# A change to a kernel

A Trainium2 kernel in Tile. Each change is traced through the code before it is run; then its result is given, and at the end why.

## The inputs

From the reference program:

~~~python
D_MODEL = 2048
BATCH = 1
SEQ = 256
DEPTH = 1
MEM_LEN = 256
RMS_EPS = 1e-6
MLSTM_HEADS = 4
MLSTM_WIDTH = D_MODEL // 2
MLSTM_V_DIM = MLSTM_WIDTH // MLSTM_HEADS
MLSTM_QK_DIM = MLSTM_V_DIM // 2
MLSTM_QK_WIDTH = MLSTM_HEADS * MLSTM_QK_DIM
MLSTM_CHUNK = 64
GATE_SOFTCAP = 15.0
RWKV_WIDTH = D_MODEL // 2
RWKV_HEAD = 64
RWKV_HEADS = RWKV_WIDTH // RWKV_HEAD
RWKV_DECAY_RANK = 64
RWKV_A_RANK = 64
RWKV_GATE_RANK = 160
RWKV_GN_EPS = 64e-5
MLSTM_COLS = (MLSTM_QK_WIDTH, MLSTM_QK_WIDTH, MLSTM_WIDTH, MLSTM_WIDTH, MLSTM_HEADS, MLSTM_HEADS)
RWKV_COLS = (RWKV_WIDTH, RWKV_WIDTH, RWKV_WIDTH, RWKV_DECAY_RANK, RWKV_A_RANK, RWKV_GATE_RANK)
MLSTM_TOTAL = sum(MLSTM_COLS)
RWKV_TOTAL = sum(RWKV_COLS)
GATE_TOTAL = 2 * D_MODEL
IN_COLS = MLSTM_TOTAL + RWKV_TOTAL + GATE_TOTAL
XATTN_HEADS = 4
XATTN_HEAD_DIM = 128
XATTN_WIDTH = XATTN_HEADS * XATTN_HEAD_DIM
D_FF = 4 * D_MODEL
CONV_WIDTH = 3
kernel_name = "hybrid_mlstm_rwkv7_gated_xattn_convffn"
~~~

The reference program's inputs, by name, type and shape:

~~~text
x: float32 [1, 256, 2048]
mem: float32 [1, 256, 2048]
mix_pre_norm: float32 [1, 2048]
w_in: float32 [1, 2048, 10536]
mlstm_b_i: float32 [1, 4]
mlstm_b_f: float32 [1, 4]
mlstm_head_norm: float32 [1, 1024]
rwkv_mu: float32 [1, 3360]
rwkv_w0: float32 [1, 1024]
rwkv_w_up: float32 [1, 64, 1024]
rwkv_a0: float32 [1, 1024]
rwkv_a_up: float32 [1, 64, 1024]
rwkv_g_up: float32 [1, 160, 1024]
rwkv_k_k: float32 [1, 1024]
rwkv_k_a: float32 [1, 1024]
rwkv_r_k: float32 [1, 16, 64]
rwkv_ln_g: float32 [1, 1024]
rwkv_ln_b: float32 [1, 1024]
w_branch_a: float32 [1, 1024, 2048]
w_branch_b: float32 [1, 1024, 2048]
w_mix_out: float32 [1, 2048, 2048]
mix_post_norm: float32 [1, 2048]
xattn_pre_norm: float32 [1, 2048]
mem_norm: float32 [1, 2048]
xattn_wq: float32 [1, 2048, 512]
xattn_wkv: float32 [1, 2048, 1024]
xattn_wo: float32 [1, 512, 2048]
xattn_post_norm: float32 [1, 2048]
ffn_pre_norm: float32 [1, 2048]
ffn_w_up: float32 [1, 2048, 16384]
ffn_conv_w: float32 [1, 3, 16384]
ffn_conv_b: float32 [1, 16384]
ffn_w_down: float32 [1, 8192, 2048]
ffn_post_norm: float32 [1, 2048]
~~~

## The kernel

This version passes the check below. Parts that the changes do not touch are left out, as marked.

~~~python
import math
from contextlib import ExitStack
import numpy as np
import concourse.bass as bass
import concourse.tile as tile
from concourse import mybir
F32 = mybir.dt.float32
F32R = mybir.dt.float32r
AF = mybir.ActivationFunctionType
ALU = mybir.AluOpType
AX = mybir.AxisListType
P = 128
D = 2048
S = 256
# ... lines 15 to 40 left out
        self.eng, self.fixed, self.per, self.spent = eng, fixed, per, 0.0
# ... lines 42 to 71 left out
    def add(self, gen, chain=0, phase=0, back=False, ahead_of=None, free=False):
# ... lines 73 to 96 left out
        for _ in range(n):
# ... lines 98 to 113 left out
def _layer(ctx, tc, nc, d, dbg):
# ... lines 115 to 118 left out
    wp = ctx.enter_context(tc.tile_pool(name="wp", bufs=4))
    mp = ctx.enter_context(tc.tile_pool(name="mp", bufs=1))
    pp = ctx.enter_context(tc.tile_pool(name="pp", bufs=4, space=bass.MemoryType.PSUM))
    def U(name, shape=None, dt=F32):
        return mp.tile(shape or [P, 8, S], dt, tag="U", bufs=7, name=name)
    def T2(name, shape=None, dt=F32):
        return mp.tile(shape or [P, 2, S], dt, tag="T2", bufs=6, name=name)
    def big(name, shape=None, dt=F32):
        return mp.tile(shape or [P, KD, S], dt, tag="big", bufs=2, name=name)
    def hT(name):
        return mp.tile([P, KD, S], F32R, tag="hT", bufs=2, name=name)
    def C(name, tag, shape=None, dt=F32):
        return mp.tile(shape or [P, S], dt, tag=tag, bufs=1, name=name)
    def small(name, shape, bufs=2):
        return mp.tile(shape, F32, tag="sm_" + name, bufs=bufs, name=name)
    def acc(name, shape=None):
        return pp.tile(shape or [P, 512], F32, tag="acc", bufs=4, name=name)
    def aux(name, shape=None):
        return pp.tile(shape or [P, 512], F32, tag="aux", bufs=4, name=name)
    def mm(out, lhsT, rhs, start=True, stop=True):
        pe.matmul(out, lhsT, rhs, start=start, stop=stop, skip_group_check=True)
    def keep_warm(n):
        q = aux("warm", [P, P])
        for _ in range(n):
# ... lines 143 to 151 left out
    def ccol(n, w, o=0):
        return con[:, CC[n] + o:CC[n] + o + w]
    ident = ccol("id", 128)
    E2 = [slice(0, 64), slice(64, 128)]
# ... lines 156 to 185 left out
    def bc(ap, n):
        return ap.unsqueeze(1).broadcast_to((ap.shape[0], n, ap.shape[1]))
# ... lines 188 to 263 left out
    def block(kind, srcs, xs, evac, before=None, cols=512, pool_=None, pre=None, bankwise=False, tail=0):
        blocks.append(dict(kind=kind, srcs=srcs, xs=xs, evac=evac, before=before, cols=cols,
                           pool=pool_ or acc, pre=pre, task=None, bankwise=bankwise, tail=tail))
# ... lines 267 to 269 left out
    class Feed:
        def __init__(self, order):
# ... lines 272 to 274 left out
            self.sm = [big(f"w0{i}", [P, 4, 2, 512]) for i in range(2)]
        def begin(self):
            r = self.raw[0] = self.sm[0][:, 0]
# ... lines 278 to 283 left out
        def dma(self, upto):
            while self.nd <= min(upto, len(self.src) - 1):
                s = self.src[self.nd]
                if self.nd < 8:
                    r = self.sm[self.nd // 4][:, self.nd % 4]
                else:
                    r = wp.tile(list(s.shape), F32, tag="raw", bufs=4, name="raw")
# ... lines 291 to 302 left out
        def hi(self, upto):
            while self.ns <= min(upto, len(self.src) - 1):
# ... lines 305 to 307 left out
                nc.scalar.copy(wh, r)
                self.st[self.ns] = [wh, None]
                self.ns += 1
        def first(self):
            r, wh, wl = self.raw.pop(0), self.staged("wh", self.src[0], 0), self.staged("wl", self.src[0], 0)
            nc.vector.tensor_copy(wh[:, 0], r[:, 0])
            for kj in range(2):
                x_split(0, kj)
                if kj:
                    nc.scalar.copy(wh[:, 1], r[:, 1])
# ... lines 318 to 320 left out
        def early(self, i):
            r = self.raw.pop(i)
            wh, wl = self.staged("wh", r, i), self.staged("wl", r, i)
            nc.vector.tensor_copy(wh, r)
            nc.vector.tensor_sub(wl, r, wh)
            self.st[i] = [wh, wl]
            self.ns, self.nl = i + 1, i + 1
# ... lines 328 to 350 left out
    def visits():
        out = []
        for b in blocks:
            n = len(b["srcs"])
            if b is xv:
                out.append((b, 0, 2))
            elif b is xq_:
                out += [(b, 0, n), (xv, 2, len(xv["srcs"]))]
            elif b is entry[0]:
                out += [(v, c, c + 1) for c in range(n) for v in entry]
            elif b is not entry[1]:
                out.append((b, 0, n))
        return out
    def run():
# ... lines 365 to 372 left out
        for b, c0, c1 in order:
            if c0 == 0:
# ... lines 375 to 380 left out
                for _ in range(n):
                    if b["pool"] is acc:
                        if len(ring) >= 4:
                            side.need(ring[-4]["task"])
                        ring.append(b)
                    o = b["pool"](b["kind"], [P, 2, S] if b["kind"] == "fm" or b is xv else None)
                    b["banks"].append(o[:, 0:b["cols"]] if b["cols"] < 512 else o)
                if b["bankwise"]:
                    b["apart"] = aux("fm", [P, S])
# ... lines 390 to 396 left out
            for ci, s in enumerate(srcs):
# ... lines 398 to 401 left out
                if twin and b is entry[0]:
                    feed.early(i + 2)
# ... lines 404 to 410 left out
                for kj in range(s.shape[1]):
                    xh, xl = b["xs"](k) if kj else ahead
                    first, last = k == 0, k == nk - 1
                    if b["kind"] == "fm":
                        steps = []
                        for m in range(nm):
                            o = banks[m // 2][:, m % 2]
                            a, c = wh[:, kj, m * P:(m + 1) * P], wl[:, kj, m * P:(m + 1) * P]
                            steps.append([(o, a, xh, first and m % 2 == 0, False), (o, c, xh, False, last),
# ... lines 420 to 425 left out
                        elif entry and b is entry[0] and k < 4:
                            steps = [[v[0] for v in steps], [v[1] for v in steps], [v[2] for v in steps]]
                        elif b is blocks[0] and k < 4:
# ... lines 429 to 434 left out
                    elif b is xv:
# ... lines 436 to 449 left out
            if nt:
# ... lines 451 to 453 left out
                for s in tail:
                    w = feed.st.pop(i)
                    for kj in range(s.shape[1]):
                        steps.append((w[0][:, kj], w[1][:, kj]) + tuple(ahead[len(steps)]))
# ... lines 458 to 492 left out
            if end:
                b["task"] = side.add(b["evac"](banks))
                if b is xq_ or b is xk:
                    side.need(b["task"])
                pend.append(b["task"])
# ... lines 498 to 528 left out
    M, tasks = {}, {}
    flip = [0]
    def PR():
        flip[0] += 1
        if flip[0] % 2:
            M["pr"] = C("pr", "bg1", [P, 2, 2, S])
        return M["pr"][:, 1 - flip[0] % 2]
    def shiftmix(out, pr, mi, rows=slice(0, P)):
        act.activation(out[rows], pr[rows], AF.Copy, scale=om[rows, mi:mi + 1])
        dve.scalar_tensor_tensor(out[rows, 1:S], pr[rows, 0:S - 1], pcol("mu", mi)[rows], out[rows, 1:S],
                                 op0=ALU.mult, op1=ALU.add)
    def statistic():
        dve.tensor_scalar(om, pcol("mu", 0, 27), -1.0, 1.0, op0=ALU.mult, op1=ALU.add)
        dve.tensor_scalar(oka, pcol("ka", 0, 8), -1.0, 1.0, op0=ALU.mult, op1=ALU.add)
# ... lines 543 to 545 left out
        yield from st0.finish(3)
    def sm_evac(ps):
        s1, s2 = T2("smw"), C("smr", "mt1", [P, 2, 96])
# ... lines 549 to 554 left out
        for _ in range(3):
            yield
        pr, p2 = aux("smT", [P, 2, S]), aux("smT", [P, S])
# ... lines 558 to 562 left out
        wa, gl = C("wa", "m0"), T2("gl")
# ... lines 564 to 568 left out
        R = [T2("rows") for _ in range(4)]
        M["rows"] = R
        tasks["gates"] = side.add(gates(), chain=1)
        act.copy(R[0][0:4, 0], p2[32:36])
        act.copy(R[0][0:4, 1], p2[64:68])
# ... lines 574 to 576 left out
    def sm_rest(wa, gl0, gl1):
        hid = [C("xw", "mt1", dt=F32R), C("xa", "mt0", dt=F32R)]
        uh, ul = U("uh", [P, 2, 1024], F32R), C("ul", "au0", [P, 1024], F32R)
        for i, h in enumerate(hid):
            act.copy(h[E2[i]], wa[E2[i]])
            dve.tensor_sub(h[E2[1 - i]], wa[E2[i]], h[E2[i]])
            act.copy(uh[E2[i], i], up[E2[i]])
            yield
            act.copy(uh[E2[1 - i], i], up[E2[i]])
            if i == 0:
                ud = C("ud", "au1", [P, 1024], F32R)
                nc.scalar.copy(ud, up)
                dve.spent += 1135.0
# ... lines 590 to 592 left out
        outs = [("lw", "w0"), ("at", "a0")]
        for name, bias in outs:
            M[name] = U(name)
        for _ in range(4):
            yield
        for p2 in range(4):
            qs = [aux("zwa", [P, 2, S]) for _ in range(2)]
            cs = [slice((p2 * 2 + j) * P, (p2 * 2 + j + 1) * P) for j in range(2)]
            for i in range(2):
                for j in range(2):
                    mm(qs[i][:, j], uh[:, i, cs[j]], hid[i], start=(j == 0), stop=False)
            for j in range(2):
                for i in range(2):
                    mm(qs[i][:, j], ul[E2[i], cs[j]], hid[i][E2[i]], start=False)
            for i, (name, bias) in enumerate(outs):
                for j in range(2):
                    p = p2 * 2 + j
                    act.activation(M[name][:, p], qs[i][:, j], AF.Sigmoid, bias=pcol(bias, p))
# ... lines 611 to 620 left out
    def gates():
        act.copy(id4, con[0:4, 0:4])
# ... lines 623 to 631 left out
        dve.tensor_scalar(R[0], R[0], CAP, None, op0=ALU.mult)
# ... lines 633 to 638 left out
        dve.scalar_tensor_tensor(R[4], R[4], -1.0, R[5], op0=ALU.mult, op1=ALU.add)
        yield
        dve.tensor_tensor_scan(R[5], seg[0:4], R[4], 0.0, op0=ALU.mult, op1=ALU.add)
        dve.tensor_scalar(R[2], seg[0:4], 1.0, 1e30, op0=ALU.subtract, op1=ALU.mult)
# ... lines 643 to 662 left out
        for dq in (1, 2, 3):
            for c in range(4):
                if c < dq:
                    dve.tensor_scalar(csr[dq][:, c], cl4[:, c], wsum[:, c, dq:dq + 1], None, op0=ALU.add)
                elif c < 2 * (dq // 2) + 2:
                    pool.tensor_copy(csr[dq][:, c], cl4[:, c])
            yield
        for _ in range(4):
            yield
        fl = lambda v: v.rearrange("p c t -> p (c t)")
        q8 = aux("gcol", [P, 8, 4])
# ... lines 674 to 679 left out
        pw = U("pw", [P, 4, 384])
        M["pw"] = pw
        g2 = T2("g2", dt=F32R)
        split(g2[0:4, 0], g2[0:4, 1], R[6])
        for _ in range(4):
            yield
        qs = [aux("gbc", [P, 2, S]) for _ in range(2)]
        for h2, q in enumerate(qs):
            for j in range(2):
                sel = id4[:, h2 * 2 + j:h2 * 2 + j + 1].broadcast_to((4, P))
                mm(q[:, j], sel, g2[0:4, 0], stop=False)
                mm(q[:, j], sel, g2[0:4, 1], start=False)
        for h2, q in enumerate(qs):
# ... lines 693 to 701 left out
        for o in (0, 256):
            for e in range(2):
                v = pw[E2[e], :, o + e * 64:o + e * 64 + 64]
                dve.tensor_mul(v, v, bc(ccol("im", 64)[E2[e]], 4))
            pool.memset(pw[E2[1], :, o:o + 64], 0.0)
        yield
    pce = cp.tile([P, 8, 4], F32, name="pce")
    def r_evac(hf):
        def gen(ps):
            if hf == 0:
                yield from statistic()
                M["rr"] = U("rr")
            for g in range(2):
                pr = PR()
                dve.tensor_mul(pr, ps[g], bc(st0.rb, 2))
                yield
                for j in range(2):
                    p = hf * 4 + g * 2 + j
                    shiftmix(M["rr"][:, p], pr[:, j], p)
                yield
        return gen
    def k_evac(hf):
        def gen(ps):
            if hf == 0:
                M["KR"] = big("KR", [P, 8, 4, 2, 64])
                M["BK"] = big("BK", [P, 8, 4, 2, 64])
            kr = M["BK"].rearrange("p a c s t -> p a (c s t)")
            for g in range(2):
                pr = PR()
                dve.tensor_mul(pr, ps[g], bc(st0.rb, 2))
# ... lines 732 to 741 left out
    def k_group(p0):
        yield from side.patience(tasks["smr"], 60)
        KR, BK, at, lw, rr = M["KR"], M["BK"], M["at"], M["lw"], M["rr"]
        ss = slice(p0, p0 + 2)
        yield from side.patience(tasks["gates"], 60)
        if p0 == 0:
            tables("natural_log_exp_and_others")
        if p0 % 4:
            kt = U("kt", [P, 4, 2, S])
            k2, kk, nr, ep = (kt[:, i] for i in range(4))
        else:
            kt = [C("kt", f"au{i}", [P, 2, 2, S]) for i in range(2)]
            k2, kk, nr, ep = (kt[i // 2][:, i % 2] for i in range(4))
        kr = BK.rearrange("p a c s t -> p a (c s t)")[:, ss, 0:S]
        f8 = lambda v: v.rearrange("p a (c t) -> p (a c) t", c=4)
        KR8, BK8 = (v[:, ss].rearrange("p a c s t -> p (a c) s t") for v in (KR, BK))
        cum = lw[:, ss]
        for j in range(2):
            dve.tensor_tensor_scan(cum[:, j], seg, cum[:, j], 0.0, op0=ALU.mult, op1=ALU.add)
# ... lines 761 to 763 left out
        q = yield from head_sums("ssk", nr)
# ... lines 765 to 770 left out
        for j in range(2):
            act.activation(k2[:, j], at[:, p0 + j], AF.Identity, scale=pcol("ka", p0 + j), bias=oka[:, p0 + j:p0 + j + 1])
        dve.tensor_mul(kk, kk, nr)
        dve.tensor_mul(KR8[:, :, 1], f8(rr[:, ss]), f8(ep))
        dve.scalar_tensor_tensor(KR8[:, :, 0, 1:64], f8(kk)[:, :, 1:64], -1.0, f8(ep)[:, :, 0:63],
                                 op0=ALU.mult, op1=ALU.mult)
        dve.tensor_scalar(KR8[:, :, 0, 0], f8(kk)[:, :, 0], -1.0, None, op0=ALU.mult)
        pool.tensor_copy(pce[:, ss], ep.rearrange("p a (c t) -> p a c t", c=4)[:, :, :, 63])
        dve.tensor_mul(k2, kr, k2)
        yield
        act.activation(nr, cum, AF.Exp, scale=-DECAY)
        dve.tensor_mul(kk, kk, at[:, ss])
        yield
        for e in range(2):
            dve.tensor_mul(BK8[E2[e], :, e], f8(kk)[E2[e]], f8(nr)[E2[e]])
            dve.tensor_mul(BK8[E2[e], :, 1 - e], f8(k2)[E2[e]], f8(nr)[E2[e]])
        yield
        for j in range(2):
            dve.scalar_tensor_tensor(rr[:, p0 + j], rr[:, p0 + j], pcol("rk", p0 + j), k2[:, j], op0=ALU.mult, op1=ALU.mult)
        yield
    def head_sums(name, v):
        h, l = T2("hsh", dt=F32R), T2("hsl", dt=F32R)
        yield
        split(h, l, v)
        for _ in range(4):
            yield
        q = aux(name, [P, 2, S])
        for j in range(2):
            mm(q[:, j], bones, h[:, j], stop=False)
            mm(q[:, j], bones, l[:, j], start=False)
        return q
    def inverses():
        yield from side.patience(tasks["k"], 60)
        KR, BK = M["KR"], M["BK"]
        flat = lambda v: v.rearrange("p a b -> p (a b)")
        sm = ccol("sm", 64)
        comp = C("comp", "bg0", [P, 32, 32])
# ... lines 808 to 824 stand in the diff
                    for e in range(2):
                        mm(qs[hf][e][:, j], flat(BK[E2[e], hf * 4 + j, c]), flat(KR[E2[e], hf * 4 + j, c]))
            for hf in range(2):
                for e in range(2):
                    nc.scalar.copy(gr[hf][:, e], qs[hf][e][:, :, 64:128])
                    nc.vector.tensor_mul(ab[hf][:, e], qs[hf][e][:, :, 0:64], bc(sm, 4))
            if c == 0:
                yield
            for hf in range(2):
# ... lines 834 to 840 stand in the diff
                dve.spent += 900.0
                yield
        yield from paced(gram(0))
        yield from paced(gram(1))
        yield from paced(gram(2))
# ... lines 846 to 860 stand in the diff
        tmp = C("tmp", "bg0", [P, 1024])
        for j in range(31):
            n = 31 - j, j + 1
            o = tmp[:, 0:n[0] * n[1]].rearrange("p (r i) -> p r i", r=n[0])
            dve.tensor_tensor(o, A[:, j + 1:32, j].unsqueeze(2).broadcast_to((P,) + n),
                              L[:, j, 0:j + 1].unsqueeze(1).broadcast_to((P,) + n), op=ALU.mult)
            dve.tensor_add(L[:, j + 1:32, 0:j + 1], L[:, j + 1:32, 0:j + 1], o)
            if j % 2:
                yield
        dve.spent += 1135.0
        yield
        nc.vector.transpose(flat(M["cmt"][:, 0]), L.rearrange("p c i -> p i c"))
        M["m0"] = C("m", "m0", [P, 2, 4, 32])
        for hf in range(2):
            nc.vector.tensor_copy(M["m0"][:, hf], M["cmt"][:, 0, :, hf * 4:hf * 4 + 4].rearrange("p s j -> p j s"))
        dve.transpose(flat(M["cmt"][:, 1]), flat(L))
        M["inv"] = True
        start_rwkv()
        yield
    def start_rwkv():
        if M.get("inv") and ("v", 0) in M and ("v", 1) in M and "r" not in tasks:
            tasks["r"] = side.add(rwkv(), chain=GAP, phase=5)
    def v_evac(hf):
        def gen(ps):
            if hf == 0:
                M["vT"], M["vt"] = U("vT"), U("vt", [P, 2, 1024])
            for g in range(2):
                p0 = hf * 4 + g * 2
                pr = PR()
                dve.tensor_mul(pr, ps[g], bc(st0.rb, 2))
# ... lines 891 to 894 left out
            for _ in range(4):
                yield
            qs = [aux("vt", [P, 4, 128]) for _ in range(2)]
            for t in range(2):
                for j in range(4):
                    pe.transpose(qs[t][:, j], M["vT"][:, hf * 4 + j, t * P:(t + 1) * P], ident)
            for t in range(2):
                act.copy(M["vt"][:, t, hf * 512:(hf + 1) * 512], qs[t])
# ... lines 903 to 905 left out
            tasks["bon", hf] = side.add(bonus(hf), back=True, ahead_of=tasks["inv"])
        return gen
    def bonus(hf):
        yield from side.patience(tasks["k"], 60)
        M["bv"] = M["vT"]
        for g in range(2):
            p0 = hf * 4 + g * 2
            q = yield from head_sums("bon", M["rr"][:, p0:p0 + 2])
            dve.tensor_mul(M["bv"][:, p0:p0 + 2], q, M["vT"][:, p0:p0 + 2])
            yield
    T = [cp.tile([P, 4, 64], F32, name=f"T{hf}") for hf in range(2)]
    GAP = 3
    def rwkv():
        KR, BK, vt, cmt = M["KR"], M["BK"], M["vt"], M["cmt"]
        sm, im = ccol("sm", 64), ccol("im", 64)
        flat = lambda ap: ap.rearrange("p a t -> p (a t)")
        bd = bc(ccol("bd", 64), 4).rearrange("p j (b s) -> p j b s", b=2)
        H = range(2)
        heads = [(hf, j, e) for hf in H for j in range(4) for e in H]
        bg = C("bg", "bg0", [P, 2, 512])
        bkt = [bg[:, hf].rearrange("p (j t) -> p j t", j=4) for hf in H]
        gr = M["gr"]
        ab, uv = M["ab"], [v[:, 1] for v in M["au"]]
        m0, m1 = M["m0"], C("m", "m1", [P, 2, 4, 32])
# ... lines 930 to 954 stand in the diff
        def inverse(c, hf, k):
            return cmt[:, k, :, c * 8 + hf * 4:c * 8 + hf * 4 + 4].rearrange("p s j -> p j s")
        def diagonal(c):
            for hf in H:
                dve.tensor_copy(m0[:, hf], inverse(c, hf, 0))
        def transposed(c):
            for hf in H:
                dve.tensor_mul(mt[hf].rearrange("p j (b s) -> p j b s", b=2),
                               inverse(c, hf, 1).unsqueeze(2).broadcast_to((P, 4, 2, 32)), bd)
        def values(c):
            for hf in H:
                v = vt[E2[c % 2], c // 2, hf * 512:(hf + 1) * 512].rearrange("p (j e v) -> p e j v", j=4, e=2)
                for e in H:
                    act.copy(uv[hf][E2[1 - e], e], v[:, e])
        def carried(c):
            for hf in H:
                for e in H:
                    act.copy(ab[c][hf][E2[e], e], KR[E2[e], hf * 4:hf * 4 + 4, c, 0])
                    act.copy(uv[hf][E2[e], e], T[hf][E2[e]])
        def quarter(name, c, js, more):
            q = aux(name, [P, 512])
            if more:
                turn(q[:, 256:512].rearrange("p (j t) -> p j t", j=2), c, 1, js)
            return q, q[:, 0:256].rearrange("p (h j s) -> p h j s", h=2, j=4)
        def level1(c, q, v, more):
            for hf, j, e in heads:
                mm(v[quart[1][e], hf, j], ab[c][hf][quart[0][e], e, j, 32:64], m0[quart[0][e], hf, j])
            def evac():
                act.copy(m1[quart[1][0]], v[quart[1][0]])
                dve.tensor_copy(m1[quart[1][1]], v[quart[1][1]])
                if more:
                    act.copy(flat(bkt[1][:, 0:2]), q[:, 256:512])
            return evac
        dve.spent += 350.0
        transposed(0)
        values(0)
        yield
        level1(0, *quarter("lv1", 0, (0, 1), True), True)()
        yield
        for c in range(4):
            more = c < 3
            if c % 2 == 0:
                ysb = [C(f"ysb{hf}", f"ysb{hf}", [P, 8, 64]) for hf in H]
            q, v = quarter("lv2", c, (2, 3), more)
            x = aux("X", [P, 2, 4, 64])
            for hf, j, e in heads:
                r = slice(0, P) if c else E2[1 - e]
# ... lines 1002 to 1008 stand in the diff
                for e in H:
                    r = quart[0][e]
                    dve.tensor_copy(mt[hf][r, :, 32:64], v[r, hf])
                    act.copy(uv[hf][E2[e], e], x[E2[e], hf])
            if more:
                act.copy(flat(bkt[1][:, 2:4]), q[:, 256:512])
            for f in ev:
                f()
            yield
            if more:
                diagonal(c + 1)
            yield
            if c == 2:
                yield from turned(0, ysb_done)
                yield
            q = aux("U", [P, 2, 4, 64])
            ev = []
# ... lines 1026 to 1032 stand in the diff
                act.copy(uv[hf][E2[0], 0], q[E2[0], hf])
                dve.tensor_copy(uv[hf][E2[1], 1], q[E2[1], hf])
            if more:
                act.copy(bkt[0], qb)
            for f in ev:
                f()
            yield
            if more:
                transposed(c + 1)
            yield
            if more:
                lv1 = quarter("lv1", c + 1, (0, 1), c + 1 < 3)
                q = aux("Tn", [P, 2, 4, 64])
                for hf, j, e in heads:
# ... lines 1047 to 1053 stand in the diff
            f = level1(c + 1, *lv1, c + 1 < 3) if more else None
            if more:
                for hf in H:
                    pcb = pce[:, hf * 4:hf * 4 + 4, c].unsqueeze(2).broadcast_to((P, 4, 64))
                    if c:
                        dve.tensor_add(T[hf], T[hf], q[:, hf])
                        dve.tensor_mul(T[hf], T[hf], pcb)
                    else:
                        dve.tensor_mul(T[hf], q[:, hf], pcb)
            cr = E2[c % 2]
            for hf in H:
# ... lines 1065 to 1074 stand in the diff
            if more:
                values(c + 1)
                yield
                carried(c + 1)
            yield
            if c % 2:
                ysb_done = ysb
                yield from norm(ysb, [gr[hf][1].rearrange("p e j t -> p (e j) t") for hf in H])
        yield from turned(1, ysb)
        tasks["hb"] = side.add(hb_split(), back=True)
    def norm(ysb, sqs):
        for hf, y in enumerate(ysb):
            mean = small("gm", [P, 8])
            dve.tensor_reduce(mean, y, axis=AX.X, op=ALU.add)
            dve.tensor_scalar(mean, mean, -1.0 / 64, None, op0=ALU.mult)
            dve.tensor_add(y, y, mean.unsqueeze(2).broadcast_to((P, 8, 64)))
            act.activation(sqs[hf], y, AF.Square)
            yield
        rs = []
        for hf in range(2):
            var = small("gv", [P, 8])
            dve.tensor_reduce(var, sqs[hf], axis=AX.X, op=ALU.add)
            rs.append(small("gr", [P, 8]))
            rstd_of(rs[hf], var, 64, GN_EPS)
        yield
        for hf, y in enumerate(ysb):
            dve.tensor_mul(y, y, rs[hf].unsqueeze(2).broadcast_to((P, 8, 64)))
        yield
    def turned(tt, ysb):
        for hf in range(2):
            side.need(tasks["bon", hf])
        qs = [aux("yT", [P, 4, 128]) for _ in range(2)]
        for hf, y in enumerate(ysb):
            for j in range(4):
                pe.transpose(qs[hf][:, j], y[:, j * 2:j * 2 + 2].rearrange("p a b -> p (a b)"), ident)
        for hf in range(2):
            for j in range(4):
                p = hf * 4 + j
                o = M["bv"][:, p, tt * P:(tt + 1) * P]
                dve.scalar_tensor_tensor(o, qs[hf][:, j], pcol("lng", p), o, op0=ALU.mult, op1=ALU.add)
        yield
    def q_evac(i):
        def gen(ps):
            if i == 0:
                yield from side.patience(tasks["k"], 12)
                M["qk"] = U("qk")
            qk = M["qk"]
            for g in range(2):
                o = qk[:, i * 4 + g * 2:i * 4 + g * 2 + 2]
                if i == 0:
                    dve.tensor_mul(o, ps[g], bc(st0.rb, 2))
                else:
                    dve.scalar_tensor_tensor(o, ps[g], 128 ** -0.5, bc(st0.rb, 2), op0=ALU.mult, op1=ALU.mult)
                yield
            if i == 1:
                side.need(tasks["gates"])
                for h2 in range(2):
                    qs = [aux("sc", [P, 384]) for _ in range(2)]
                    for h in (h2 * 2, h2 * 2 + 1):
                        for jt in range(2):
                            mm(qs[h % 2][:, jt * 256:jt * 256 + 256 - jt * 128], qk[:, 4 + h, jt * 128:(jt + 1) * 128],
                               qk[:, h, jt * 128:256])
                    for h in (h2 * 2, h2 * 2 + 1):
                        dve.tensor_mul(M["pw"][:, h], M["pw"][:, h], qs[h % 2])
                    yield
        return gen
    def vm_evac(n):
        def gen(ps):
            if n == 0:
                M["vm"] = U("vm", [P, 2, 1024])
# ... lines 1145 to 1148 left out
    def o_evac(n):
        def gen(ps):
            if n == 0:
                side.need(tasks["bon", 1])
                M["so"] = U("so", [P, 2, 1024])
# ... lines 1154 to 1162 left out
    def mlstm():
        pw, vm, so = M["pw"], M["vm"], M["so"]
        M["pws"] = T2("pws")
        dve.tensor_add(M["pws"].rearrange("p a b -> p (a b)").rearrange("p (h q) -> p h q", h=4),
                        pw[:, :, 128:256], pw[:, :, 256:384])
        for t in range(2):
            js = [0] if t == 0 else [0, 1]
            qd = aux("den", [P, 4])
# ... lines 1171 to 1175 left out
            qn = [aux("num", [P, 2, 256]) for _ in range(2)]
# ... lines 1177 to 1186 left out
            for h in range(4):
                if h % 2 == 0:
                    jk = T2("jk")
# ... lines 1190 to 1194 left out
            for h in range(4):
                o = so[:, t, h * 256:(h + 1) * 256]
                dve.scalar_tensor_tensor(o, qn[h // 2][:, h % 2], r[:, h:h + 1], o, op0=ALU.mult, op1=ALU.mult)
            yield
        ha = [U(f"ha{i}", dt=F32R) for i in range(2)]
        M["ha"] = ha
        for k4 in range(2):
            qs = [aux("haT", [P, 2, S]) for _ in range(2)]
            for j in range(4):
                for t in range(2):
                    k = k4 * 4 + j
                    pe.transpose(qs[j // 2][:, j % 2, t * P:(t + 1) * P], so[:, t, k * P:(k + 1) * P], ident)
            for j in range(4):
                k = k4 * 4 + j
                split_gain(ha[0][:, k], ha[1][:, k], qs[j // 2][:, j % 2], pcol("hn", k))
            yield
    def hb_split():
        need_ha()
        gl0, gl1 = M["gl"]
        gup = [C("gup", f"au{i}", [P, 2, 512]) for i in range(2)]
# ... lines 1215 to 1217 left out
        hb = [U(f"hb{i}", dt=F32R) for i in range(2)]
        M["hb"] = hb
        gs, g3 = T2("gs", dt=F32R), C("g3", "m0", dt=F32R)
        split(gs[:, 0], gs[:, 1], gl0)
        act.copy(g3[0:32], gl1[0:32])
        dve.tensor_sub(g3[32:64], gl1[0:32], g3[0:32])
        act.copy(g3[64:96], gl1[0:32])
        yield
        yield
        for p2 in range(4):
            if p2 % 2 == 0:
                w = gup[p2 // 2]
                wh, wl = C("gwh", "bg0", [P, 2, 512], F32R), C("gwl", "bg1", [P, 512], F32R)
                split(wh[:, 0], wl, w[:, 0])
                act.copy(wh[0:32, 1], w[0:32, 1])
                dve.tensor_sub(wh[64:96, 1], w[0:32, 1], wh[0:32, 1])
                act.copy(wh[32:64, 1], w[0:32, 1])
                for _ in range(4):
                    yield
            s2 = slice(p2 * 2, p2 * 2 + 2)
            q = aux("zg", [P, 2, S])
# ... lines 1239 to 1244 left out
            for j in range(2):
                p = p2 * 2 + j
                dve.scalar_tensor_tensor(M["bv"][:, p], M["bv"][:, p], pcol("lnb", p), q[:, j], op0=ALU.add, op1=ALU.mult)
            split(hb[0][:, s2], hb[1][:, s2], M["bv"][:, s2])
            yield
    def gate_evac(i, cb):
        def gen(ps):
            sg = [T2("sg") for _ in range(2)]
            M["sg", i, cb] = sg
            for g in range(2):
                dve.tensor_mul(sg[g], ps[g], bc(st0.rb, 2))
# ... lines 1256 to 1258 left out
    def br_evac(i, cb):
        def gen(ps):
            sg = M["sg", i, cb]
            if cb == 0 and i == 0:
                M["pa"] = [U("pa0"), U("pa1")]
# ... lines 1264 to 1276 left out
    def y_evac(b, st, key, gname):
        def gen(ps):
            if b == 0:
                M[key] = [U("z0"), U("z1")]
# ... lines 1281 to 1289 left out
            if b == 3:
                yield from st.finish_row()
        return gen
    TH = [slice(0, P), slice(P, S)]
    def y_last(b, st, key, gname):
# ... lines 1295 to 1299 left out
        def gain():
            M["xg"] = T2("xg")
            act.activation(M["xg"][:, 0], M["xr"][0][:, 0], AF.Identity, scale=pcol("fg", 0))
        def mid(ps):
            M["sql"] = C("sql", "bg0", [P, 2, S])
# ... lines 1305 to 1321 left out
    class Residual:
        def __init__(self, st, key, st2, hi, lo, gname, early):
            self.a = (st, key, hi, lo, gname)
            self.early, self.stats = early, None
            self.st2, self.ready = st2, 0
            self.task = side.add(self.run(), chain=2 if early else 0)
        def run(self):
            st, key, hi, lo, gname = self.a
            z, xr = M[key], M["xr"]
            for _ in range(10):
# ... lines 1332 to 1337 left out
            if not self.early:
                keep_warm(5)
            def parts(i, js=(0, 1)):
# ... lines 1341 to 1343 left out
                for j in js:
                    k = i * 2 + j
                    dve.scalar_tensor_tensor(lo[:, k], part(xr, i)[:, j], pcol(gname, k), hi[:, k],
                                             op0=ALU.mult, op1=ALU.subtract)
                self.ready = i + 1
            def scale(i):
                dve.tensor_mul(part(z, i), part(z, i), bc(rb, 2))
            def add(i):
                dve.tensor_add(part(xr, i), part(xr, i), part(z, i))
            if self.early:
                yield
            a, x = part(z, 0), part(xr, 0)
            for j in range(2):
                if j == 0 and not self.early:
                    for t in TH:
                        dve.tensor_mul(a[:, 0, t], a[:, 0, t], rb[:, t])
                    for t in TH:
                        dve.scalar_tensor_tensor(hi[:, 0, t], a[:, 0, t], pcol(gname, 0), M["xg"][:, 0, t],
                                                 op0=ALU.mult, op1=ALU.add)
# ... lines 1363 to 1365 left out
                if j == 0 and not self.early:
                    dve.scalar_tensor_tensor(lo[:, 0], x[:, 0], pcol(gname, 0), hi[:, 0], op0=ALU.mult,
                                             op1=ALU.subtract)
            if self.early:
# ... lines 1370 to 1375 left out
            for i in range(1, 8):
# ... lines 1377 to 1382 left out
                if i == 1 and not self.early:
                    side.more()
                if self.early:
# ... lines 1386 to 1389 left out
                elif i == 6:
                    self.stats = side.add(self.squares(), chain=1)
                yield
        def squares(self):
# ... lines 1394 to 1396 left out
            for _ in range(2):
                yield
            yield from self.st2.finish_row()
        def wait(self, n):
            for _ in range(n):
# ... lines 1402 to 1406 left out
        def tile(self, k):
            n = min(k // 2 + (3 if self.early else 2), 8)
# ... lines 1409 to 1413 left out
    for hf in range(2):
        block("fm", W("w_in", 2 + hf), xs0, k_evac(hf))
    for hf in range(2):
# ... lines 1417 to 1431 left out
    def mem_prep():
        M["mh"], M["ml"] = hT("mh"), hT("ml")
        ts = []
        for c in range(10):
            if c % 2 == 0 and c < 8:
                ts.append(C("mem", f"bg{c // 2 % 2}", [P, 4, S]))
# ... lines 1438 to 1445 left out
        yield from stm.finish()
# ... lines 1447 to 1462 left out
    def load_x():
        M["xr"] = [U("xr0"), U("xr1")]
# ... lines 1465 to 1480 left out
    def kx_evac(ps):
        M["kT"] = [T2("kT") for _ in range(2)]
        for g in range(2):
            dve.tensor_mul(M["kT"][g], ps[g], bc(stm.rb, 2))
        yield
    def qx_evac(ps):
        M["qT"] = [T2("qT") for _ in range(2)]
        M["pl"] = U("pl", [P, 4, 2, S], F32R)
        for g in range(2):
            act.copy(M["qT"][g], ps[g])
        tasks["sm"] = side.add(stagger([softmax(h) for h in range(4)]), chain=1, free=True)
        yield
    def vx_half(ps, g):
        if g == 0:
            M["xv"] = C("xv", "bg0", [P, 2, 512], F32R)
            M["xvl"] = [C("xvl", f"gx{t}", [P, 512], F32R) for t in range(2)]
# ... lines 1497 to 1499 left out
        for t in range(2):
            nc.vector.scalar_tensor_tensor(M["xvl"][t][:, c], ps[g][:, t], stm.rc[:, t:t + 1], M["xv"][:, t, c],
                                           op0=ALU.mult, op1=ALU.subtract)
    def vx_evac(ps):
        yield
    def stagger(gens):
        live, left = [], list(gens)
        live.append(left.pop(0))
        next(live[0])
        yield
        yield from M["res"].wait(4)
        n = 1
        while live or left:
            if left and n % 2 == 0:
                live.append(left.pop(0))
            n += 1
            for g in list(live):
# ... lines 1517 to 1521 left out
    def softmax(h):
        qT, kT = M["qT"], M["kT"]
        q = aux("xsc", [P, 2, S])
# ... lines 1525 to 1530 left out
        if h == 0:
            yield from M["res"].wait(4)
            M["spr"] = C("spr", "bg1", [P, 2, 2, S])
            M["sx"] = small("sx", [P, 2, 2], bufs=1)
            for i, sc in enumerate((128 ** -0.5, -128 ** -0.5)):
                dve.tensor_scalar(M["sx"][:, i], stx.rc, sc, None, op0=ALU.mult)
# ... lines 1537 to 1543 left out
        for t in range(2):
            dve.tensor_scalar(pr[:, t], pr[:, t], ps_[:, t:t + 1], None, op0=ALU.mult)
        for _ in range(3):
            yield
        q = aux("xpT", [P, 2, S])
# ... lines 1549 to 1551 left out
        if h % 2 == 0:
            M["pTs", h // 2] = C("pT", f"au{h // 2}", [P, 2, 2, S], F32R)
        M["pT", h] = M["pTs", h // 2][:, h % 2]
        act.copy(M["pT", h], q)
        nc.vector.tensor_sub(M["pl"][:, h], q, M["pT", h])
        yield
    def xo():
        M["oT"] = U("oT", [P, 2, 4, S], F32R)
        for h2 in range(2):
            q = aux("xo", [P, 2, S])
# ... lines 1562 to 1577 left out
    def need_o():
        side.need(tasks["sm"])
# ... lines 1580 to 1582 left out
        xgain, after, mid, gen = y_last(b, st3, "z2", "xpostg")
# ... lines 1584 to 1587 left out
    def start_ffn():
        M["cv"] = C("cv", "ysb0", [P, 4, P])
# ... lines 1590 to 1593 left out
    def actile(k):
        while len(M["ac"]) <= (k // 16 if k < 32 else 2 + (k - 32) // 8):
            n = len(M["ac"])
            M["ac"].append(big("ac") if n < 2 else U("ac"))
        return M["ac"][k // 16][:, k % 16] if k < 32 else M["ac"][2 + (k - 32) // 8][:, (k - 32) % 8]
    def fu_evac(b):
        def gen(ps):
            us = [C("us", f"bg{g}", [P, 2, S]) for g in range(2)]
            tt = [[C("tg", f"m{j}") for j in range(2)], [C("tu", f"mt{j}") for j in range(2)]]
# ... lines 1603 to 1607 left out
            def taps(i):
                for j in range(2):
                    f = i * 64 + b * 2 + j
                    o, u = tt[i][j], us[i][:, j]
                    dve.scalar_tensor_tensor(o[:, 1:S], u[:, 0:S - 1], cv[:, 1, f:f + 1], o[:, 1:S],
                                             op0=ALU.mult, op1=ALU.add)
                    dve.scalar_tensor_tensor(o[:, 2:S], u[:, 0:S - 2], cv[:, 0, f:f + 1], o[:, 2:S],
                                             op0=ALU.mult, op1=ALU.add)
            if b == 0:
                yield from M["res"].wait(30)
# ... lines 1618 to 1839 left out
~~~

## The check

Each version is built for the chip and then run in the instruction-level simulator with its race detector on. The run must end, and the outputs must be finite and agree with the reference within bounds. A version can fail by a data race, a semaphore race, a deadlock, NaN or inf, wrong values, a read of memory that it has not written, or a refusal by the build. The simulator fills memory that was never written with NaN and refuses most reads of bytes that still belong to an earlier tile. Tile gives a tile its slot at its first write; tiles of one tag take their slots in the order in which the code first writes them, while other ready work may be reordered; a deadlock over slots is found when the kernel is built.

## Change 1, to the kernel above

~~~diff
--- before.py
+++ after.py
@@ -808,17 +808,21 @@
         at = comp.rearrange("p t u -> p u t")
         odd = C("bg", "bg1", [P, 2, 512])
         gx = [C("gx", f"gx{hf}", [P, 512]) for hf in range(2)]
+        spare = M["rr"].rearrange("p (a f) s -> p a (f s)", f=2)
         M["gr"] = [[v.rearrange("p (e j t) -> p e j t", e=2, j=4) for v in (gx[hf], odd[:, hf])] for hf in range(2)]
         M["au"] = [C("au", f"au{hf}", [P, 2, 2, 4, 64]) for hf in range(2)]
-        late = [v[:, 0] for v in M["au"]]
-        M["ab"] = [[T2("ab", [P, 2, 4, 64]) for _ in range(2)] for _ in range(2)] + [late, late]
+        late = [v[:, 0] for v in M["au"]], [spare[:, hf].rearrange("p (e j t) -> p e j t", e=2, j=4) for hf in range(2)]
+        M["ab"] = [[T2("ab", [P, 2, 4, 64]) for _ in range(2)] for _ in range(2)] + list(late)
         M["cmt"] = U("cmt", [P, 2, 32, 32])
         def gram(c):
             ab = M["ab"][c]
-            gr = [M["gr"][hf][c % 2] for hf in range(2)]
             if c == 2:
                 M["gr2"] = U("gr2", [P, 2, 1024])
-                gr = [M["gr2"][:, 0, hf * 512:hf * 512 + 512].rearrange("p (e j t) -> p e j t", e=2, j=4) for hf in range(2)]
+            if c > 1:
+                for hf in range(2):
+                    v = M["gr2"][:, 0, hf * 512:hf * 512 + 512] if c == 2 else spare[:, 2 + hf]
+                    M["gr"][hf].append(v.rearrange("p (e j t) -> p e j t", e=2, j=4))
+            gr = [M["gr"][hf][c] for hf in range(2)]
             qs = [[aux("gram", [P, 4, 128]) for _ in range(2)] for _ in range(2)]
             for hf in range(2):
                 for j in range(4):
@@ -834,7 +838,7 @@
                 for e in range(2):
                     for b in range(2):
                         r = slice(e * 64 + b * 32, e * 64 + b * 32 + 32)
-                        pool.tensor_copy(at[r, c * 8 + hf * 4:c * 8 + hf * 4 + 4], ab[hf][r, e, :, b * 32:b * 32 + 32])
+                        (nc.vector if c == 3 else pool).tensor_copy(at[r, c * 8 + hf * 4:c * 8 + hf * 4 + 4], ab[hf][r, e, :, b * 32:b * 32 + 32])
             yield
         def paced(gen):
             for _ in gen:
@@ -846,15 +850,7 @@
         L = M["gr2"][:, 1].rearrange("p (c i) -> p c i", c=32)
         pool.memset(L, 0.0)
         pool.memset(flat(L)[:, 0:1024:33], 1.0)
-        q = aux("gramA", [P, 8, 64])
-        for p in range(8):
-            for e in range(2):
-                mm(q[E2[e], p], BK[E2[e], p, 3, e], KR[E2[e], p, 3, 0])
-        o = at[:, 24:32]
-        nc.vector.tensor_scalar(o, q[:, :, 0:32], ccol("bd", 1), None, op0=ALU.mult)
-        nc.vector.scalar_tensor_tensor(o, q[:, :, 32:64], ccol("bd", 1, 32), o, op0=ALU.mult, op1=ALU.add)
-        dve.spent += 672.5
-        yield
+        yield from paced(gram(3))
         A = M["cmt"][:, 0]
         dve.transpose(flat(A), flat(comp))
         yield
@@ -930,25 +926,14 @@
         quart = [[slice(e * 64 + b * 32, e * 64 + b * 32 + 32) for e in H] for b in H]
         mt = [C("mt", f"mt{hf}", [P, 4, 64]) for hf in H]
         ysb = [None, None]
-        def gram(c, hf):
-            qs = [aux("gram", [P, 4, 128]) for _ in H]
-            for j in range(4):
-                for e in H:
-                    mm(qs[e][:, j], flat(BK[E2[e], hf * 4 + j, c]), flat(KR[E2[e], hf * 4 + j, c]))
-            def evac():
-                for e in H:
-                    dve.tensor_mul(ab[c][hf][:, e], qs[e][:, :, 0:64], bc(sm, 4))
-                    dve.tensor_mul(gr[hf][c % 2][:, e], qs[e][:, :, 64:128], bc(im, 4))
-            return evac
-        def early(c):
+        def unmask(c, hs):
             def mask():
-                for hf in H:
+                for hf in hs:
                     v = gr[hf][c].rearrange("p e j t -> p (e j) t")
                     nc.vector.tensor_mul(v, v, bc(im, 8))
                 dve.spent += 1345.0
             return mask
-        def booked():
-            dve.spent += 1345.0
+        masks = [(unmask(0, H), unmask(1, H)), (unmask(2, (0,)), unmask(2, (1,))), (unmask(3, (0,)), unmask(3, (1,)))]
         def turn(q, c, hf, js):
             for j in js:
                 pe.transpose(q[:, j - js[0]], flat(BK[:, hf * 4 + j, c]), ident)
@@ -1002,7 +987,7 @@
                 mm(x[E2[e], hf, j], ab[c][hf][r, e, j], uv[hf][r, e, j])
             ev = []
             if more:
-                ev.append(gram(c + 1, 0) if c == 2 else booked if c else early(0))
+                ev.append(masks[c][0])
             for hf, j, e in heads:
                 mm(v[quart[0][e], hf, j], m1[quart[1][e], hf, j], mt[hf][quart[1][e], j, 32:64])
             for hf in H:
@@ -1026,7 +1011,7 @@
             if more:
                 qb = aux("bkt", [P, 4, 128])
                 turn(qb, c, 0, (0, 1, 2, 3))
-                ev.append(gram(c + 1, 1) if c == 2 else booked if c else early(1))
+                ev.append(masks[c][1])
             for hf, j, e in heads:
                 mm(q[E2[e], hf, j], mt[hf][E2[e], j], uv[hf][E2[e], e, j])
             for hf in H:
@@ -1047,7 +1032,7 @@
                     mm(q[E2[e], hf, j], bkt[hf][:, j, e * 64:e * 64 + 64], uv[hf][:, e, j])
             qy = aux("Y", [P, 2, 4, 64])
             for hf, j, e in heads:
-                mm(qy[E2[e], hf, j], gr[hf][c % 2][:, e, j], uv[hf][:, e, j], start=(hf == 0 and j == 0), stop=(c == 0))
+                mm(qy[E2[e], hf, j], gr[hf][c][:, e, j], uv[hf][:, e, j], start=(hf == 0 and j == 0), stop=(c == 0))
             if c:
                 for hf, j, e in heads:
                     mm(qy[E2[e], hf, j], KR[E2[e], hf * 4 + j, c, 1], T[hf][E2[e], j], start=False)
@@ -1065,10 +1050,6 @@
                 ye = ysb[hf].rearrange("p (a b) v -> p b a v", b=2)
                 for e in H:
                     act.copy(ye[cr, e], qy[E2[e], hf])
-            if c == 0:
-                for hf in H:
-                    nc.vector.tensor_mul(gr[hf][0].rearrange("p e j t -> p (e j) t"),
-                                         M["gr2"][:, 0, hf * 512:hf * 512 + 512].rearrange("p (a t) -> p a t", a=8), bc(im, 8))
             if f:
                 f()
             yield
~~~

### Trace

1. The hunks in order.
 - Hunk 1: `spare` views `M["rr"]` ([P, 8, 256], tag U) as [P, 4, 512]. `M["ab"][3]` moves from `late` (tags au0/au1) to `spare[:, 0:2]`. `M["gr"][hf]` grows to four entries: chunk 2 in `gr2[:, 0]`, chunk 3 in `spare[:, 2 + hf]`.
 - Hunk 2: the diagonal copies into `at` run on `nc.vector` for chunk 3 and stay on `pool` for the others.
 - Hunk 3: the `gramA` block (one aux bank) becomes `gram(3)` (four aux banks).
 - Hunk 4: `gram(c, hf)`, `early` and `booked` inside `rwkv` become `unmask` and `masks`.
 - Hunks 5 and 6: the evacuation lists take `masks[c][0]` and `masks[c][1]`.
 - Hunk 7: the Y matmuls read `gr[hf][c]` in place of `gr[hf][c % 2]`.
 - Hunk 8: the copy of `gr2` into `gr[hf][0]` at c == 0 goes.

2. Shapes. The rearrangement `"p (a f) s -> p a (f s)"` with f=2 gives a=4 and a run of 512, contiguous in fp32. `spare[:, hf]` splits into e=2, j=4, t=64, and 2·4·64 = 512. `ab[3][0]` is rr rows 0-1, `ab[3][1]` rows 2-3, `gr[0][3]` rows 4-5 and `gr[1][3]` rows 6-7. The four are disjoint.

3. Python structure. `late = [...], [...]` is a pair of lists, and `list(late)` adds two entries after the two T2 lists, so `M["ab"]` has length 4 and `ab[2]` is still the au half. `gram(2)` appends index 2 and `gram(3)` index 3 for each hf, in that call order, so `M["gr"][hf][c]` resolves. `rwkv` takes `gr = M["gr"]` after `inverses` has run.

4. Is `gr2` written under its name first? `if c == 2` allocates it before the `c > 1` block slices it. `L` uses `[:, 1]`, the other half of 1024 columns, so zeroing `L` cannot touch chunk 2's gram.

5. `gram(3)` by hand. For j and e the matmul takes BK rows E2[e] (64 × 128) and KR rows E2[e], filling [128, 128] fp32 at `qs[hf][e][:, j]`. Four of those are 512 fp32, one bank. ACT copies columns 64:128 into `gr[hf][:, e]`, and DVE multiplies columns 0:64 by `sm` into `ab[hf][:, e]`. Only one DVE input lies in PSUM, and both outputs are fp32 in SBUF. Four aux tiles fit the tag's four slots, as for chunks 0 to 2.

6. Does the diagonal agree with `gramA`? The old matmul put `BK[E2[e], p, 3, e]` times `KR[..., 0]` on rows E2[e]. In the new gram, BK slot e supplies output rows E2[e], and the copy reads `ab[hf][r, e, :, b*32:...]` for r inside E2[e]. These are the same products. Columns 24:32 of `at` split as c*8 + hf*4, giving 24:28 and 28:32. The copies start input and output in the same quadrant, SBUF to SBUF, which is legal on VectorE. The `sm` factor matches the path of chunks 0-2.

7. Masks. gr[0] is masked by `masks[0][0]` in c=0's lv2 evacuation and gr[1] by `masks[0][1]` in c=0's U evacuation. gr[2] is masked in c=1, gr[3] in c=2. The Y of chunk 0 comes after mask 0, and the others have a whole chunk to spare. Each is masked once. At c=3 `more` is false, so `masks[3]` is never indexed. Closed.

8. Scratch reuse. `norm` overwrites `gr[hf][1]` after c=1 and c=3. Formerly chunk 3 rewrote that buffer in c=2; now chunk 3 reads index 3, so the squares damage nothing. `carried(3)` overwrites half of `ab[3]`, after `level1(3)` has issued its matmuls, as on earlier chunks. `level1` for chunk 3 reads `ab[3]`, written in `inverses`. With the old c=2 gram gone, `ab[2]` is no longer overwritten in c=2.

9. Who still reads rr? `k_group` does, and `inverses` waits on `tasks["k"]`. `bonus(hf)` also reads `M["rr"][:, p0:p0+2]`. If it is traced after `gram(3)`, it sums gram values and the result is wrong but finite. `bonus` is added with `ahead_of=tasks["inv"]` once `v_evac(hf)` ends. The v evacuations need `PR()`, vT, vt and two aux tiles, while `inverses` first waits for the k groups and then runs three paced grams. No explicit `side.need(tasks["bon", 1])` precedes `gram(3)`. Queue placement favours the right order, but the queue code is left out, so this stays possible rather than shown.

10. Slot lifetime. Tag U has 7 slots. rr formerly ended at `bonus(1)`; it now lasts to the Y of c=3. gr2 formerly ended at c=0; it now lasts to the Y of c=2. With vT, vt, cmt, gr2, pw, vm and rr live, seven are held and `so` is an eighth. `o_evac` does `side.need(tasks["bon", 1])` just before `U("so")`, which suggests rr's slot was meant for it.

11. Does waiting for a slot close a cycle? rwkv needs only aux banks and single-buffer tags, none in U, so it can advance and release vt and cmt around c=2. A cycle needs mlstm's `num` or `haT` aux tiles, which depend on `so`, to come in code ahead of rwkv's c=2 aux tiles. The order of those tasks rests on the left-out scheduler and block list. If rwkv is past c=2 by then, `so` only waits a while.

12. Removed blocks. The dropped c=2 gram carried its own PSUM reads, and Tile derives all semaphores, so no wait is lost. The deleted copy out of gr2 is replaced by the direct read of `gr[hf][2]`. PSUM use in `rwkv` falls.

13. Weighing. All indices, shapes, masks and engine rules close. Two open risks remain: a slot deadlock through `so` at the build, met first, and `bonus` traced after `gram(3)`, giving wrong values. Neither is forced by the printed lines. The riskiest new access is the write of `gram(3)` into rr; the line that closes it is `side.add(bonus(hf), back=True, ahead_of=tasks["inv"])`, so far as that queue order holds. The forecast is a narrow pass, with deadlock the main alternative.

Verdict before the run: it passes the check (chance of passing: 57 in 100).

### Result

The version deadlocked.

~~~text
DeadlockException: Deadlock detected!
Tile so_3466 (needed by I-3467, InstActivation from kernel.py::51) is waiting for a slot of tag 'U' of pool 'mp' (bufs=7); all of that tag's slots are held by cmt_2982, gr2_3097, pw_1141, rr_547, vT_1880, vm_2949, vt_1881.
Tile raw_3499 (needed by I-3500, InstDMACopy from kernel.py::291) is waiting for a slot of tag 'raw' (without tag= or offset=, a tile's tag is its name) of pool 'wp' (bufs=4); all of that tag's slots are held by raw_3402, raw_3424, raw_3446, raw_3473.
If the tiles on a line above must be live at the same time, raise bufs= for their tag or give some of them another tag.
  line 1817, in kernel: with tile.TileContext(nc) as tc:
~~~

## Trying a fix

Steps 10 and 11 found it: `so_3466` is the eighth tile for tag U's 7 slots, and `rr_547`, kept by `spare` until chunk 3's Y, holds the slot that `bonus` formerly freed. The repair tried here houses chunk 3 without `rr`, which also removes step 9's overwrite risk.

~~~diff
--- before.py
+++ after.py
@@ -809,17 +809,17 @@
         odd = C("bg", "bg1", [P, 2, 512])
         gx = [C("gx", f"gx{hf}", [P, 512]) for hf in range(2)]
-        spare = M["rr"].rearrange("p (a f) s -> p a (f s)", f=2)
+        M["gr2"] = U("gr2", [P, 2, 1024])
+        g3 = [C("g3", f"ysb{hf}", [P, 512]) for hf in range(2)]
         M["gr"] = [[v.rearrange("p (e j t) -> p e j t", e=2, j=4) for v in (gx[hf], odd[:, hf])] for hf in range(2)]
         M["au"] = [C("au", f"au{hf}", [P, 2, 2, 4, 64]) for hf in range(2)]
-        late = [v[:, 0] for v in M["au"]], [spare[:, hf].rearrange("p (e j t) -> p e j t", e=2, j=4) for hf in range(2)]
+        late = ([M["au"][0][:, hf] for hf in range(2)],
+                [M["gr2"][:, 1, hf * 512:hf * 512 + 512].rearrange("p (e j t) -> p e j t", e=2, j=4) for hf in range(2)])
         M["ab"] = [[T2("ab", [P, 2, 4, 64]) for _ in range(2)] for _ in range(2)] + list(late)
         M["cmt"] = U("cmt", [P, 2, 32, 32])
         def gram(c):
             ab = M["ab"][c]
-            if c == 2:
-                M["gr2"] = U("gr2", [P, 2, 1024])
             if c > 1:
                 for hf in range(2):
-                    v = M["gr2"][:, 0, hf * 512:hf * 512 + 512] if c == 2 else spare[:, 2 + hf]
+                    v = M["gr2"][:, 0, hf * 512:hf * 512 + 512] if c == 2 else g3[hf]
                     M["gr"][hf].append(v.rearrange("p (e j t) -> p e j t", e=2, j=4))
             gr = [M["gr"][hf][c] for hf in range(2)]
@@ -848,5 +848,5 @@
         yield from paced(gram(1))
         yield from paced(gram(2))
-        L = M["gr2"][:, 1].rearrange("p (c i) -> p c i", c=32)
+        L = M["au"][1].rearrange("p a e j t -> p (a e j t)").rearrange("p (c i) -> p c i", c=32)
         pool.memset(L, 0.0)
         pool.memset(flat(L)[:, 0:1024:33], 1.0)
@@ -922,5 +922,5 @@
         bkt = [bg[:, hf].rearrange("p (j t) -> p j t", j=4) for hf in H]
         gr = M["gr"]
-        ab, uv = M["ab"], [v[:, 1] for v in M["au"]]
+        ab, uv = M["ab"], [M["au"][1][:, hf] for hf in range(2)]
         m0, m1 = M["m0"], C("m", "m1", [P, 2, 4, 32])
         quart = [[slice(e * 64 + b * 32, e * 64 + b * 32 + 32) for e in H] for b in H]
@@ -1046,4 +1046,8 @@
                     else:
                         dve.tensor_mul(T[hf], q[:, hf], pcb)
+            if c == 0:
+                for hf in H:
+                    nc.vector.tensor_copy(gr[hf][0], gr[hf][3])
+                    gr[hf][3] = gr[hf][0]
             cr = E2[c % 2]
             for hf in H:
~~~

`rr` ends at `bonus(1)` again, so `so` is the seventh tile. Chunk 3's `ab` takes `gr2[:, 1]`; `L` moves to au1, free until `values(0)`; its `gr` waits in the ysb tags and moves at c == 0, before `ysb` is written. The new risks are `gr2` lasting to chunk 3, where `pa1` may lack a slot, and a left-out user of the ysb tags. A pass is somewhat likelier than not. Chance of passing: 64 in 100.

The patched version passed the check.

The run bears out the cause: with rr's last printed reader back in `bonus`, the six other named tiles and `so` fit seven slots. `gram(3)` stays in `inverses`, so the patch cures the fault. It gives up one gain: a copy at c == 0 returns, now for chunk 3. The forecast's `pa1` and ysb risks did not show; both rested on left-out lines. The simulator pass settles nothing about the chip.

## Why change 1 failed

The rule that the message gives is one slot per live tile of a tag, and the check's text adds that the slot is taken at the first write: seven holders of tag 'U' against bufs=7 leave no slot for the first write of `so`.

Before the change, the need in `o_evac` on `tasks["bon", 1]` came after rr's last printed reader. The change moved that reader into `rwkv`, and nothing printed there waits for `tasks["r"]`.

The second line, raw_3499, shows the weight feed stopped too. Likely the `rwkv` work that would free a slot comes behind the blocked `so` and feed; the message does not name that link.

On a chip. The build stops while the instructions are being ordered, so no program exists and nothing reaches a chip.

The trace in hindsight. Step 10 counted rightly: seven tiles held and "`so` is an eighth". The fix attempt says that steps 10 and 11 found the fault, but only step 10 did. Step 11 left the cycle open and argued against it. It said "rwkv needs only aux banks and single-buffer tags, none in U, so it can advance", and admitted a cycle only through mlstm's `num` or `haT` tiles. Its wording is also loose: `norm`, which `rwkv` calls, takes `small` tiles with two buffers, though none in U.

It left out the evacuation that first writes `so` and the weight feed; the second line of the message names a `raw` tile of that feed. The printed lines to follow were `side.need(ring[-4]["task"])` for the acc tiles, and `Feed.dma` with its four `raw` slots.

The printed code showed a need that covers `bonus(1)` while rr's last reader had moved to c == 3 in `rwkv`. With the count already at eight, step 13 should have ranked deadlock above a pass.

The second risk, in step 9, `gram(3)` overwriting rr before `bonus` reads it, was not shown by this run. The patched version lacks it, since it writes no gram into rr. It keeps gr2 until c == 3, longer than the failing version did, and still passes.

To carry over. When scratch is carved out of an existing tile of a shared tag, count the live tiles at the tag's next first write, and check that the explicit need before that write still covers the reused tile's new last reader.
